# Staggered final output projection in `last_o`, a longer pause before the flips in `late_norm`, and faster background stepping in `up_plain`

A Trainium2 kernel in Tile, reviewed for correctness before it was run.

## The reference

~~~python
import jax, jax.numpy as jnp
from jax import lax
import numpy as np
D_MODEL = 1024
BATCH = 1
SEQ = 1024
DEPTH = 2
GRID_W = 64
CTX_LEN = 256
N_MIXERS = 2
EPS = 1e-6
CHUNK = 128
A_WIDTH = 2 * D_MODEL
A_GROUPS = 8
A_GROUP_DIM = A_WIDTH // A_GROUPS
HEAD_DIM = 64
N_HEADS = D_MODEL // HEAD_DIM
N_KV_HEADS = 4
Q_PER_KV = N_HEADS // N_KV_HEADS
WINDOW = 128
BLOCK = 128
ROPE_THETA = 10000.0
N_FREQ = HEAD_DIM // 4
QKV_DIM = (N_HEADS + 2 * N_KV_HEADS) * HEAD_DIM
FFN_DIM = 2816
CONV_W = 3
N_LAYERS_A = (DEPTH + 1) // 2
N_LAYERS_B = DEPTH // 2
kernel_name = "hybrid_gmlp_swa_convglu_dit"
def rms_norm(x, g):
    xf = x.astype(jnp.float32)
    y = xf * lax.rsqrt(jnp.mean(xf * xf, axis=-1, keepdims=True) + EPS)
    return (y * g.astype(jnp.float32)).astype(x.dtype)
def layer_norm(x, g, b):
    xf = x.astype(jnp.float32)
    mu = jnp.mean(xf, axis=-1, keepdims=True)
    var = jnp.mean(jnp.square(xf - mu), axis=-1, keepdims=True)
    y = (xf - mu) * lax.rsqrt(var + EPS)
    return (y * g.astype(jnp.float32) + b.astype(jnp.float32)).astype(x.dtype)
def modulate(h, shift, scale):
    return h * (1 + scale) + shift
def chunk_mlp(h, w_in, ln_g, ln_b, w_s, b_s, w_out):
    bsz, n_tok, _ = h.shape
    z = jax.nn.gelu(h @ w_in)
    u, v = jnp.split(z, 2, axis=-1)
    v = layer_norm(v, ln_g, ln_b)
    v = v.reshape(bsz, n_tok // CHUNK, CHUNK, A_GROUPS, A_GROUP_DIM)
    s = jnp.einsum('gpq,bnqgc->bnpgc', w_s, v) + b_s.T[None, None, :, :, None]
    return (u * s.reshape(bsz, n_tok, A_WIDTH)) @ w_out
def axial_rope_tables(n_tok):
    ROWS = n_tok // GRID_W
    row = jnp.repeat(jnp.arange(ROWS), GRID_W).astype(jnp.float32)
    col = jnp.tile(jnp.arange(GRID_W), ROWS).astype(jnp.float32)
    inv_freq = ROPE_THETA ** (-(jnp.arange(N_FREQ, dtype=jnp.float32) / N_FREQ))
    ang = jnp.concatenate([row[:, None] * inv_freq, col[:, None] * inv_freq], axis=-1)
    return jnp.cos(ang), jnp.sin(ang)
def apply_rope(x, cos, sin):
    shape = (1, cos.shape[0]) + (1,) * (x.ndim - 3) + (cos.shape[-1],)
    c = cos.reshape(shape).astype(x.dtype)
    s = sin.reshape(shape).astype(x.dtype)
    x1, x2 = jnp.split(x, 2, axis=-1)
    return jnp.concatenate([x1 * c - x2 * s, x2 * c + x1 * s], axis=-1)
def qkv_heads(h, w_qkv, b_qkv):
    bsz, n_tok, _ = h.shape
    qkv = h @ w_qkv + b_qkv
    q, k, v = jnp.split(qkv, [N_HEADS * HEAD_DIM, (N_HEADS + N_KV_HEADS) * HEAD_DIM], axis=-1)
    q = q.reshape(bsz, n_tok, N_KV_HEADS, Q_PER_KV, HEAD_DIM)
    k = k.reshape(bsz, n_tok, N_KV_HEADS, HEAD_DIM)
    v = v.reshape(bsz, n_tok, N_KV_HEADS, HEAD_DIM)
    return q, k, v
def softmax_with_sink(logits, sink):
    sink_col = jnp.broadcast_to(sink.astype(jnp.float32)[None, :, :, None, None], logits.shape[:-1] + (1,))
    p = jax.nn.softmax(jnp.concatenate([logits, sink_col], axis=-1), axis=-1)
    return p[..., :-1]
def window_attention(h, hc, w_qkv, b_qkv, sink, w_o, cos, sin, with_ctx_out):
    bsz, n_tok, _ = h.shape
    scale = HEAD_DIM ** -0.5
    sink = sink.reshape(N_KV_HEADS, Q_PER_KV)
    q, k, v = qkv_heads(h, w_qkv, b_qkv)
    qc, kc, vc = qkv_heads(hc, w_qkv, b_qkv)
    q = apply_rope(q, cos, sin)
    k = apply_rope(k, cos, sin)
    n_blk = n_tok // BLOCK
    band = 3 * BLOCK
    pad = ((0, 0), (BLOCK, BLOCK), (0, 0), (0, 0))
    kp = jnp.pad(k, pad)
    vp = jnp.pad(v, pad)
    qb = jnp.moveaxis(q.reshape(bsz, n_blk, BLOCK, N_KV_HEADS, Q_PER_KV, HEAD_DIM), 1, 0)
    rel = jnp.arange(BLOCK)[:, None] - jnp.arange(band)[None, :] + BLOCK
    in_window = jnp.abs(rel) <= WINDOW
    def one_block(args):
        j, qj = args
        kj = lax.dynamic_slice_in_dim(kp, j * BLOCK, band, axis=1)
        vj = lax.dynamic_slice_in_dim(vp, j * BLOCK, band, axis=1)
        kpos = j * BLOCK - BLOCK + jnp.arange(band)
        valid = in_window & ((kpos >= 0) & (kpos < n_tok))[None, :]
        s_lat = jnp.einsum('bqhgd,bkhd->bhgqk', qj, kj).astype(jnp.float32) * scale
        s_lat = jnp.where(valid, s_lat, -jnp.inf)
        s_ctx = jnp.einsum('bqhgd,bkhd->bhgqk', qj, kc).astype(jnp.float32) * scale
        p = softmax_with_sink(jnp.concatenate([s_lat, s_ctx], axis=-1), sink)
        p_lat = p[..., :band].astype(vj.dtype)
        p_ctx = p[..., band:].astype(vc.dtype)
        return (jnp.einsum('bhgqk,bkhd->bqhgd', p_lat, vj)
                + jnp.einsum('bhgqk,bkhd->bqhgd', p_ctx, vc))
    out = lax.map(one_block, (jnp.arange(n_blk), qb))
    y = jnp.moveaxis(out, 0, 1).reshape(bsz, n_tok, N_HEADS * HEAD_DIM) @ w_o
    if not with_ctx_out:
        return y, None
    s_cc = jnp.einsum('bqhgd,bkhd->bhgqk', qc, kc).astype(jnp.float32) * scale
    p_cc = softmax_with_sink(s_cc, sink).astype(vc.dtype)
    yc = jnp.einsum('bhgqk,bkhd->bqhgd', p_cc, vc).reshape(bsz, hc.shape[1], N_HEADS * HEAD_DIM) @ w_o
    return y, yc
def conv_ffn(h, w_up, conv_w, conv_b, w_down):
    a, b = jnp.split(h @ w_up, 2, axis=-1)
    ap = jnp.pad(a, ((0, 0), (1, 1), (0, 0)))
    a = ap[:, :-2] * conv_w[0] + ap[:, 1:-1] * conv_w[1] + ap[:, 2:] * conv_w[2] + conv_b
    return (jax.nn.gelu(a) * b) @ w_down
def setup_inputs(seed: int = 0) -> dict:
    key = jax.random.key(seed)
    ks = jax.random.split(key, 24)
    n = lambda k, shape: jax.random.normal(k, shape, jnp.float32)
    D, E, F = D_MODEL, A_WIDTH, FFN_DIM
    return {
        "x": n(ks[0], (BATCH, SEQ, D)),
        "c": n(ks[1], (BATCH, D)),
        "ctx": n(ks[2], (BATCH, CTX_LEN, D)),
        "c_ctx": n(ks[3], (D,)),
        "ada_w": n(ks[4], (DEPTH, D, 6 * D)) * (0.5 * D ** -0.5),
        "ada_b": n(ks[5], (DEPTH, 6 * D)) * 0.01,
        "norm_g": 1.0 + 0.05 * n(ks[6], (DEPTH, 4, D)),
        "a_w_in": n(ks[7], (N_LAYERS_A, D, 2 * E)) * D ** -0.5,
        "a_ln_g": 1.0 + 0.05 * n(ks[8], (N_LAYERS_A, E)),
        "a_ln_b": 0.02 * n(ks[9], (N_LAYERS_A, E)),
        "a_w_s": n(ks[10], (N_LAYERS_A, A_GROUPS, CHUNK, CHUNK)) * CHUNK ** -0.5,
        "a_b_s": 1.0 + 0.05 * n(ks[11], (N_LAYERS_A, A_GROUPS, CHUNK)),
        "a_w_out": n(ks[12], (N_LAYERS_A, E, D)) * E ** -0.5,
        "b_w_qkv": n(ks[13], (N_LAYERS_B, D, QKV_DIM)) * D ** -0.5,
        "b_b_qkv": 0.02 * n(ks[14], (N_LAYERS_B, QKV_DIM)),
        "b_sink": n(ks[15], (N_LAYERS_B, N_HEADS)),
        "b_w_o": n(ks[16], (N_LAYERS_B, N_HEADS * HEAD_DIM, D)) * (N_HEADS * HEAD_DIM) ** -0.5,
        "f_w_up": n(ks[17], (DEPTH, D, 2 * F)) * D ** -0.5,
        "f_conv_w": n(ks[18], (DEPTH, CONV_W, F)) * CONV_W ** -0.5,
        "f_conv_b": 0.02 * n(ks[19], (DEPTH, F)),
        "f_w_down": n(ks[20], (DEPTH, F, D)) * F ** -0.5,
    }
def reference(x, c, ctx, c_ctx, ada_w, ada_b, norm_g, a_w_in, a_ln_g, a_ln_b, a_w_s, a_b_s,
              a_w_out, b_w_qkv, b_b_qkv, b_sink, b_w_o, f_w_up, f_conv_w, f_conv_b, f_w_down):
    n_tok = x.shape[1]
    cos, sin = axial_rope_tables(n_tok)
    silu_c = jax.nn.silu(c)
    silu_cc = jax.nn.silu(c_ctx)
    for i in range(DEPTH):
        last = i == DEPTH - 1
        mod_lat = (silu_c @ ada_w[i] + ada_b[i])[:, None, :]
        mod_ctx = (silu_cc @ ada_w[i] + ada_b[i])[None, None, :]
        sh1, sc1, g1, sh2, sc2, g2 = jnp.split(mod_lat, 6, axis=-1)
        csh1, csc1, cg1, csh2, csc2, cg2 = jnp.split(mod_ctx, 6, axis=-1)
        h = modulate(rms_norm(x, norm_g[i, 0]), sh1, sc1)
        hc = modulate(rms_norm(ctx, norm_g[i, 0]), csh1, csc1)
        j = i // N_MIXERS
        if i % N_MIXERS == 0:
            y = chunk_mlp(h, a_w_in[j], a_ln_g[j], a_ln_b[j], a_w_s[j], a_b_s[j], a_w_out[j])
            yc = None if last else chunk_mlp(hc, a_w_in[j], a_ln_g[j], a_ln_b[j], a_w_s[j], a_b_s[j], a_w_out[j])
        else:
            y, yc = window_attention(h, hc, b_w_qkv[j], b_b_qkv[j], b_sink[j], b_w_o[j], cos, sin, not last)
        x = x + g1 * rms_norm(y, norm_g[i, 1])
        if not last:
            ctx = ctx + cg1 * rms_norm(yc, norm_g[i, 1])
        h = modulate(rms_norm(x, norm_g[i, 2]), sh2, sc2)
        x = x + g2 * rms_norm(conv_ffn(h, f_w_up[i], f_conv_w[i], f_conv_b[i], f_w_down[i]), norm_g[i, 3])
        if not last:
            hc = modulate(rms_norm(ctx, norm_g[i, 2]), csh2, csc2)
            ctx = ctx + cg2 * rms_norm(conv_ffn(hc, f_w_up[i], f_conv_w[i], f_conv_b[i], f_w_down[i]), norm_g[i, 3])
    return x
_drawn_inputs = setup_inputs
def setup_inputs(seed=0):
    import zlib
    import numpy as np
    out = dict(_drawn_inputs(seed))
    spreads = {}
    factors = {'a_ln_g': 5.141, 'a_ln_b': 8.0, 'a_b_s': 5.321, 'b_sink': 8.0, 'f_conv_b': 7.998}
    for name, (base, spread) in spreads.items():
        noise = np.random.default_rng([zlib.crc32(name.encode()), seed]).standard_normal(out[name].shape)
        drawn = base * np.exp(spread * noise) if base else spread * noise
        out[name] = __import__('jax').numpy.asarray(drawn.astype(out[name].dtype))
    for name, factor in factors.items():
        out[name] = (out[name] * factor).astype(out[name].dtype)
    return out
~~~

## The kernel before

This version passed the check below.

Parts that the change does not touch are left out, as marked.

~~~python
from contextlib import ExitStack
import numpy as np
import concourse.bass as bass
import concourse.tile as tile
from concourse import mybir
from concourse.masks import make_identity
from concourse._compat import with_exitstack
F32 = mybir.dt.float32
F32R = mybir.dt.float32r
AF = mybir.ActivationFunctionType
ALU = mybir.AluOpType
P = 128
D = 1024
KD = D // P
SEQ = 1024
CTX = 256
E = 2048
FFN = 2816
NF = FFN // P
EPS = 1e-6
BIG = 1.0e30
HD = 64
NH = 16
NKV = 4
FB = 4
# ... lines 26 to 31 left out
):
# ... lines 33 to 45 left out
    V, S, G, T = Engine(nc.vector, "V"), Engine(nc.scalar, "S"), Engine(nc.gpsimd, "G"), Engine(nc.tensor, "T")
    Q = Engine(nc.sync, "Q")
    const = ctx.enter_context(tc.tile_pool(name="const", bufs=1))
    sb = ctx.enter_context(tc.tile_pool(name="sb", bufs=1))
    stage_pool = {}
    def open_pool(name):
        if stage_pool:
            stage_pool.pop("guard").__exit__(None, None, None)
        stage_pool["guard"] = tc.tile_pool(name=name, bufs=1, reuse_waits="tile")
        stage_pool["pool"] = stage_pool["guard"].__enter__()
    open_pool("mix")
    ps = ctx.enter_context(tc.tile_pool(name="ps", bufs=1, space=bass.MemoryType.PSUM))
    dr = ctx.enter_context(tc.tile_pool(name="dr", bufs=1, space=bass.MemoryType.DRAM))
# ... lines 59 to 62 left out
    def t_raw():
        return sb.tile([P, 1024], F32, name=nm("raw"), tag="raw", bufs=3)
    def t_row(dt=F32, shape=(P, 1024)):
        return sb.tile(list(shape), dt, name=nm("row"), tag="row", bufs=10)
    def t_tmp(shape=(P, 648), dt=F32):
        return stage_pool["pool"].tile(list(shape), dt, name=nm("tmp"), tag="tmp", bufs=8)
    def t_big(shape, dt=F32R):
        return stage_pool["pool"].tile(list(shape), dt, name=nm("big"), tag="big", bufs=8)
    def t_act(shape=(P, 2, 644), dt=F32R):
        return stage_pool["pool"].tile(list(shape), dt, name=nm("act"), tag="act", bufs=6)
    def t_y(shape=(P, 5, 1024), dt=F32):
        return stage_pool["pool"].tile(list(shape), dt, name=nm("y"), tag="y", bufs=1)
    def t_acc():
        return stage_pool["pool"].tile([P, 1024], F32, name=nm("acc"), tag="acc", bufs=2)
    def t_gate():
        return sb.tile([P, 1024], F32, name=nm("gate"), tag="gate", bufs=2)
    def t_sm(w=2):
        return sb.tile([P, w], F32, name=nm("sm"), tag="sm", bufs=24)
    def t_w(tag, dt=F32R, shape=(P, 1024)):
        return sb.tile(list(shape), dt, name=nm(tag), tag=tag, bufs=4)
    def psA(shape=(P, 2, 512)):
        return ps.tile(list(shape), F32, name=nm("psA"), tag="psA", bufs=2)
    def psB(shape=(P, 512)):
        return ps.tile(list(shape), F32, name=nm("psB"), tag="psB", bufs=4)
# ... lines 87 to 95 left out
    def w_rows(w, row, col):
        return wsplit(w[row:row + 2 * P, col:col + 512].rearrange("(k p) n -> p k n", p=P), 2)
    def mm3(p, wh, wl, xh, xl, first, last):
        T.matmul(p, wh, xh, start=first, stop=False)
        T.matmul(p, wh, xl, start=False, stop=False)
        T.matmul(p, wl, xh, start=False, stop=last)
    vec = lambda v: v.rearrange("(k p) -> k p", p=P)
    def load_rows(dviews):
        R = sum(v.shape[0] for v in dviews)
# ... lines 105 to 110 left out
    def cols_of(rows, R, name, wide=False):
        p = psA((P, P)) if wide else psB((P, P))
        T.transpose(out=p[:, :R], in_=rows[:R, :], identity=ident[:R, :R])
        cols = const.tile([P, R], F32, name=name)
        V.tensor_copy(cols, p[:, :R])
        return cols
    ident = const.tile([P, P], F32, name="ident")
    make_identity(nc, ident)
    ones_r = const.tile([P, P], F32R, name="ones")
# ... lines 120 to 123 left out
    mhalf = const.tile([P, 1], F32, name="mhalf")
    G.memset(mhalf, -0.5)
    mone = const.tile([P, 2], F32, name="mone")
    G.memset(mone, -1.0)
    rstT = const.tile([P, 96], F32, name="rstT")
    modc = const.tile([P, 8, 2, 8], F32, name="modc")
# ... lines 130 to 155 left out
    def ada_gate(l, m, streams, accs, own):
# ... lines 157 to 159 left out
        for s, acc in zip(streams, accs):
# ... lines 161 to 166 left out
            for h in range(2):
                hs = slice(h * 512, (h + 1) * 512)
                p = (psA if own else psB)((P, 512))
                T.matmul(p, ones_r, hi[:, hs], start=True, stop=False)
                T.matmul(p, ones_r, lo[:, hs], start=False, stop=True)
                V.tensor_tensor(out=g[:, hs], in0=p, in1=bb[:, hs], op=ALU.add)
            V.tensor_tensor(out=g, in0=g, in1=ng, op=ALU.mult)
            gates[(l, m, s)] = g
        yield
    def ada_cols(l, m, streams, accs, wide=False):
        for s, acc in zip(streams, accs):
            if (l, m) == (0, 0):
                p = psB()
                for k in range(KD):
                    T.matmul(p[:, k:k + 1], acc[:, k * P:(k + 1) * P], ones[:, 0:1], start=True, stop=True)
                finish_cols(l, m, s, p[:, 0:KD], slice(0, KD))
                continue
            tot = t_sm(KD)
            pw = psA((P, KD, P)) if wide else None
            for q in range(2):
                p = pw[:, 4 * q:4 * q + 4, :] if wide else psB((P, 4, P))
                for k in range(4):
                    kk = 4 * q + k
                    T.transpose(out=p[:, k, :], in_=acc[:, kk * P:(kk + 1) * P], identity=ident)
                V.tensor_reduce(out=tot[:, 4 * q:4 * q + 4], in_=p, op=ALU.add, axis=mybir.AxisListType.X)
            finish_cols(l, m, s, tot, slice(0, KD))
            if wide:
                yield
        yield
    def ada_steps(l, m, streams, own=False):
        accs = [(t_gate if own else t_acc)() for _ in streams]
        yield from ada_sums(l, m, streams, accs)
        yield from (ada_gate(l, m, streams, accs, own) if m in (2, 5) else ada_cols(l, m, streams, accs))
    gates = {}
    def chain(*gens):
        for g in gens:
# ... lines 203 to 206 left out
    xs = [None] + [dr.tile([10 * P, D], F32, name=f"xs{i}") for i in range(1, 4)]
    xT = [dr.tile([P, KD, 10 * P], F32, name=f"xT{i}") for i in range(4)]
    vscr = [dr.tile([5 * P, E], F32, name=f"vscr{i}") for i in range(2)]
    qscr = dr.tile([SEQ, 2 * D], F32, name="qscr")
    qraw = dr.tile([3, P, 512], F32, name="qraw")
    oscr = dr.tile([P, KD, 2, SEQ], F32, name="oscr")
    actd = dr.tile([NF, P, SEQ + CTX], F32, name="actd")
    woscr = dr.tile([2, KD, P, 2, 512], F32, name="woscr")
# ... lines 215 to 219 left out
    def rstd_of(src, spare=None):
        if spare is None:
            junk = t_tmp((P, 1024), mybir.dt.bfloat16)
        else:
# ... lines 224 to 231 left out
    def normed(src, dst, spare=None):
        r = rstd_of(src, spare)
        G.tensor_scalar(out=dst, in0=src, scalar1=r, scalar2=0.0, op0=ALU.mult, op1=ALU.add)
    def flip(stage, t, xn, wide=False, mod=None):
        xt = t_row(shape=(P, KD, P))
        pw = psA((P, KD, P)) if wide else None
        pq = [pw[:, 4 * q:4 * q + 4, :] if wide else psB((P, 4, P)) for q in range(2)]
        for k in range(KD):
            T.transpose(out=pq[k // 4][:, k % 4, :], in_=xn[:, k * P:(k + 1) * P], identity=ident)
        for k in range(KD if mod else 0):
            gg, sh = (mod_cols(mod[0], m, 0 if t < 8 else 1)[:, k:k + 1] for m in (mod[1] + 1, mod[1]))
            if k % 2:
                V.tensor_scalar(out=xt[:, k, :], in0=pq[k // 4][:, k % 4, :], scalar1=gg, scalar2=sh,
                                op0=ALU.mult, op1=ALU.add)
            else:
                S.activation(xt[:, k, :], pq[k // 4][:, k % 4, :], AF.Identity, bias=sh, scale=gg)
        for q in range(0 if mod else 2):
            S.copy(xt[:, 4 * q:4 * q + 4, :], pq[q])
        S.dma_start(xT[stage][:, :, t * P:(t + 1) * P], xt)
        return xt
    def hk(hb, z, k):
        if (z, k // 2) not in hb:
            hb[z, k // 2] = t_big((P, 2, 648))
        return hb[z, k // 2][:, k % 2, :]
# ... lines 256 to 285 left out
    def up_cols(p, w, hb, c0, hw, halves=(0, 1)):
        wh, wl = w
        for k in range(KD):
            for i, (a, z) in enumerate(((wh, 0), (wh, 1), (wl, 0))):
                b = hk(hb, z, k)
                for h in halves:
                    T.matmul(p[:, h, :hw], a[:, k, :], b[:, c0 + h * hw:c0 + (h + 1) * hw],
                             start=(k == 0 and i == 0), stop=(k == KD - 1 and i == 2))
    def wo_steps():
        for k in range(KD):
            raw = t_raw()
            Q.dma_start(raw, w_o[0, k * P:(k + 1) * P, :])
            hi, lo = t_row(F32R), t_row(F32R)
            S.copy(hi, raw)
            V.tensor_sub(lo, raw, hi)
            for z, (w, eng) in enumerate(((hi, S), (lo, G))):
                eng.dma_start(woscr[:, k, :, z, :].rearrange("h p n -> p h n"),
                              w.bitcast(F32).rearrange("p (h n) -> p h n", h=2))
            yield
    active, mode = [], {"wide": False}
    def tick():
        for gen in list(active):
            if next(gen, 1):
                active.remove(gen)
    def flushes(wide=False):
        while active:
            mode["wide"] = wide
            tick()
            mode["wide"] = False
            yield
    def gated(p, gate, y, part, junk):
        ss = t_sm(1)
        S.activation(junk, p, AF.Square, accum_out=ss)
        V.tensor_tensor(out=y, in0=p, in1=gate, op=ALU.mult)
        G.tensor_scalar(out=ss, in0=ss, scalar1=1.0 / D, scalar2=part, op0=ALU.mult, op1=ALU.add)
        return ss
    def late_norm(stage, t, banks, gate, mod, on_flip):
        xr = t_row()
        Q.dma_start(xr, src_row(stage, t))
        y = t_row()
        ss = EPS
        for h in range(2):
            hs = slice(h * 512, (h + 1) * 512)
            ss = gated(banks[h], gate[:, hs], y[:, hs], ss, y.bitcast(mybir.dt.bfloat16)[:, 1024 * h:1024 * h + 512])
        yield 0
        r = t_sm(1)
        G.tensor_tensor(out=r, in0=ss, in1=mhalf, op=ALU.pow)
        V.scalar_tensor_tensor(out=xr, in0=y, scalar=r, in1=xr, op0=ALU.mult, op1=ALU.add)
        yield 0
        normed(xr, y, y)
        S.dma_start(xs[stage + 1][t * P:(t + 1) * P, :], xr)
        yield 0
        xt = flip(stage + 1, t, y, mode["wide"], mod)
        on_flip(t, xt)
    def post_norm(stage, t, y, gate, on_flip=None, spare=None, mod=None, own=False):
        xr = t_row()
        Q.dma_start(xr, src_row(stage, t))
        r = rstd_of(y, t_row() if own else None)
        yield 0
        z = t_row() if spare and not own else y
        scaled = V.scalar_tensor_tensor(out=z, in0=y, scalar=r, in1=gate, op0=ALU.mult, op1=ALU.mult)
        y = z
        if stage != 2:
            tc.keep_in_program_order(scaled)
        V.tensor_tensor(out=xr, in0=xr, in1=y, op=ALU.add)
        yield 0
        normed(xr, y, y if spare else None)
        S.dma_start(xs[stage + 1][t * P:(t + 1) * P, :], xr)
        yield 0
        yield 0
        xt = flip(stage + 1, t, y, mode["wide"], mod)
        if on_flip:
            on_flip(t, xt)
    def lazy_y():
        box = []
        def y():
            if not box:
                box.append(t_y())
            return box[0]
        return y
    def down_group(w, f0, nf, acts, joff, y, first, order, last=None, build=iter(()), mids=(), own={}):
        units = {}
        def get(h, u):
            if (h, u) not in units:
                n = min(2, nf - 2 * u)
                units[(h, u)] = w_rows(w, (f0 + 2 * u) * P, h * 512)
            return units[(h, u)]
        part = {}
        def mms(h, i, fs):
            if (h, i) not in part:
                part[(h, i)] = psB()
            j = joff[i]
            for f in fs:
                wh, wl = get(h, f // 2)
                ah, al = acts[f // 2]
                mm3(part[(h, i)], ah[:, f % 2, j:j + P], al[:, f % 2, j:j + P], wh[:, f % 2, :], wl[:, f % 2, :],
                    f == 0, f == nf - 1)
        def one(h, i, f0=0):
            mms(h, i, range(f0, nf))
            p = part.pop((h, i))
            hs = slice(h * 512, (h + 1) * 512)
            yv = y()[:, i, hs]
            if first:
                S.copy(yv, p)
            else:
                V.tensor_tensor(out=own[i][:, hs] if i in own else yv, in0=p, in1=yv, op=ALU.add)
        lead = {i: nf - 2 for i in order[:3]} if last is not None else {}
        step(build)
        if mids:
# ... lines 395 to 404 left out
        if own:
            seq = [(0, i) for i in order[:3]] + [(1, i) for i in order] + [(0, i) for i in order[3:]]
        for n, (h, i) in enumerate(seq):
            if n and h < seq[n - 1][0]:
                units.clear()
            one(h, i, lead.get(i, 0) if h == 0 else 0)
            step(build)
            if last is not None:
                last(i, i not in [j for _, j in seq[n + 1:]])
    def finisher(stage, tiles, y, gate, order, on_flip=None, mod=None, own={}):
        def last(i, whole):
            t = tiles[i]
            if mod:
                for pn in held:
                    next(pn, None)
            elif whole:
                tick()
            if not whole:
                return
            pn = post_norm(stage, t, own.get(i, y()[:, i, :]), gate(t), on_flip, mod is not None, mod, i in own)
            next(pn)
            if not mod:
                active.append(pn)
                return
            held.append(pn)
            if len(held) > 3:
                active.append(pn)
            if i in own:
                next(pn)
        held = []
        return last
    LAT, MIX = [0, 1, 2, 3, 4], [5, 6, 7, 8, 9]
# ... lines 437 to 441 left out
    class AdaBlock:
# ... lines 443 to 471 left out
        def finish(self):
            k0, nk = self.k0, self.nk
            p = pts[k0][:, 1, 256:256 + 2 * nk]
            for s in (1, 0):
                finish_cols(0, s, 0, p[:, s * nk:(s + 1) * nk], slice(k0, k0 + nk))
    raws, w0, pts, tms = {}, {}, {}, {}
    def w_load(u, nb=0):
        raws[nb, u] = t_raw()
        Q.dma_start(raws[nb, u].rearrange("p (a b) -> p a b", a=2),
                    w_in[0][u * 256:u * 256 + 2 * P, E + nb * 512:E + nb * 512 + 512]
                    .rearrange("(k p) n -> p k n", p=P))
    def w_hi(u, nb=0):
        hi, lo = t_w("wh"), t_w("wl")
        w0[nb, u] = (hi.rearrange("p (a b) -> p a b", a=2), lo.rearrange("p (a b) -> p a b", a=2))
        S.copy(hi, raws[nb, u])
# ... lines 487 to 510 left out
    def cols_in(rows, R, name):
        p = psA((P, P))[:, :R]
        T.transpose(out=p, in_=rows[:R, :], identity=ident[:R, :R])
        cl = const.tile([P, R], F32, name=name)
# ... lines 515 to 658 left out
    def gmlp(si, hb, tiles, gate, extra, between, pre_last, on_flip=None, head=None, order=(0, 1, 2, 3, 4), mod=None):
        st = const.tile([P, 5, 24], F32, name=nm("st"))
# ... lines 661 to 771 left out
        group(3, finisher(0, tiles, y, gate, order, on_flip, mod, own), pre_last(),
              (lambda: s_part(14, True), lambda: s_part(15, True)), own)
    def ffn(l, stage, hb, W, nb, tiles, joff, gate, extra, pre_last, n_extra=1):
        hw, nbh = W // 2, 1 if nb <= 512 else 2
        bw = nb // nbh
# ... lines 777 to 821 left out
    COMBOS = ("a11", "s2", "s1", "s3", "a12", "a22", "s4")
# ... lines 823 to 825 left out
    def weights(l, f, out, plain):
# ... lines 827 to 830 left out
        def pair(*parts):
            hi, lo = t_w("wh"), t_w("wl")
            o = 0
            for src, names in parts:
                n = src.shape[-1]
                split_into((hi[:, o:o + n], lo[:, o:o + n]), src)
                for i, name in enumerate(names):
                    a = o + i * 512
                    out[name] = [t[:, a:a + 512].rearrange("p (k n) -> p k n", n=P) for t in (hi, lo)]
# ... lines 840 to 862 left out
    def lat_ffn(l, stage, n0, halos, gate, between, steady, ctx=None, after=None):
# ... lines 864 to 869 left out
        HL = {}
        for n in COMBOS:
            for c in range(2):
                HL[n, c] = [pool.tile([P, 2, 512 + off[n]], F32R, name=nm("cmb"), tag="cmb%d_%d%s%d" % (l, z, n, c),
                                      bufs=1) for z in range(2)]
        keep = pool.tile([P, NF], F32, name=nm("keep"), tag="keep", bufs=1)
        def t_s():
            return pool.tile([P, 512], F32, name=nm("s"), tag="s", bufs=2)
        A21 = [t_row(F32R, (P, 2, 2, 256)) for c in range(2)] if n0 else None
        def combine(g):
            for c in range(2):
# ... lines 881 to 887 left out
                def put(n, src):
                    o = off[n] + g * 256
                    split_into([HL[n, c][z][:, :, o:o + 256] for z in range(2)], src)
                if ctx is not None:
                    lo, hi = (0, 4) if g == 0 else (0, 1)
                    for q in range(2):
# ... lines 894 to 919 left out
        def edge(xt):
            for q, n in enumerate(("a11", "a12")):
                for c in range(2):
                    both = xt[:, 4 * q + 2 * c:4 * q + 2 * c + 2, 0:1].to_broadcast([P, 2, 2])
# ... lines 924 to 926 left out
        def conv_gate(f, a, N, b, where):
# ... lines 928 to 930 left out
            V.scalar_tensor_tensor(out=c, in0=a[:, 2:2 + N], scalar=cw[:, 2 * NF + f:2 * NF + f + 1], in1=c,
                                   op0=ALU.mult, op1=ALU.add)
            def rest():
                S.activation(c, c, AF.Gelu_apprx_tanh)
                cv = c.rearrange("p (h n) -> p h n", n=256) if len(b.shape) == 3 else c
                V.tensor_tensor(out=cv, in0=cv, in1=b, op=ALU.mult)
                Q.dma_start(actd[f, :, where:where + N], c)
            late.append(rest)
            if len(b.shape) == 3 or N < 512:
                run_late()
# ... lines 941 to 944 left out
        def next_weights(nxt):
            W = ahead.pop("W")
            if nxt is None:
                return W, iter(())
            ahead["W"] = {}
            return W, weights(l, nxt[0], ahead["W"], nxt[1] in ("plain", "ctx"))
        def up_ctx(f, nxt, fill):
            W, more = next_weights(nxt)
            banks = [psB() for _ in range(2)]
            for bank, names in zip(banks, (("b11", "b21"), ("b12", "b22"))):
                for q in range(2):
                    for k in range(4):
                        wh, wl = (W[names[q]][z][:, k, :] for z in range(2))
                        mm3(bank[:, 0:CTX], wh, wl, cx[0, q][:, k, :], cx[1, q][:, k, :],
                            q == 0 and k == 0, q == 1 and k == 3)
                if bank is banks[0]:
                    a = t_row(shape=(P, 1028))
                    for e in (0, 1 + CTX):
                        G.memset(a[:, e:e + 1], 0.0)
                    S.copy(a[:, 1:1 + CTX], bank[:, 0:CTX])
                step(more)
                step(fill)
            step(more, 9)
            conv_gate(f, a, CTX, banks[1][:, 0:CTX], SEQ)
        def up_plain(f, nxt, fill):
            W, more = next_weights(nxt)
            X, X2, pY = psB(), psB(), psA()
            Y, Y2 = pY[:, 0, :], pY[:, 1, :]
            for pair_, half in ((("b11", "b21"), X), (("b12", "b22"), Y)):
                for q in range(2):
                    for k in range(4):
                        wh, wl = (W[pair_[q]][z][:, k, :] for z in range(2))
                        c, kk = k // 2, k % 2
                        first = HL["a11" if q == 0 else "a12", c]
                        second = [A21[c][:, z] for z in range(2)] if q == 0 else [t[:, :, 0:256] for t in HL["a22", c]]
                        lead = 2 if half is X else 0
                        for out, src, lo, n in ((half[:, 0:256 + lead], first, 2 - lead, 256 + lead),
                                                ((X2 if half is X else Y2)[:, 0:256], second, 0, 256)):
                            st, sp = q == 0 and k == 0, q == 1 and k == 3
                            xh, xl = (t[:, kk, lo:lo + n] for t in src)
                            T.matmul(out, wh, xh, start=st, stop=False, skip_group_check=True)
                            T.matmul(out, wh, xl, start=False, stop=False, skip_group_check=True)
                            T.matmul(out, wl, xh, start=False, stop=sp, skip_group_check=True)
                    step(fill)
                    step(more)
                if half is X:
                    a = t_row(shape=(P, 1028))
                    G.memset(a[:, 0:1], 0.0)
                    S.copy(a[:, 1:257], X[:, 2:258])
                    S.copy(a[:, 513:514], X[:, 1:2])
                    S.copy(a[:, 257:513], X2[:, 0:256])
                    G.tensor_copy(keep[:, f:f + 1], a[:, 512:513])
            step(more, 9)
            conv_gate(f, a, 512, pY[:, :, 0:256], 0)
        def up(f, groups, nxt):
            W, more = next_weights(nxt)
            ng = len(groups)
            n = 256 * ng
            c0 = 256 * groups[0]
            def product(bank, a, b, fresh):
                for k in range(4):
                    wh, wl = (W[b][z][:, k, :] for z in range(2))
                    lo = c0 + off[a]
                    xh, xl = (HL[a, k // 2][z][:, k % 2, lo:lo + n] for z in range(2))
                    out = bank[:, 0:n]
                    T.matmul(out, wh, xh, start=fresh and k == 0, stop=False, skip_group_check=True)
                    T.matmul(out, wh, xl, start=False, stop=False, skip_group_check=True)
                    T.matmul(out, wl, xh, start=False, stop=k == 3, skip_group_check=True)
            N = 512 * ng
            def halves(t):
                return t.rearrange("p (g h n) -> p g h n", h=2, n=256)
            def wide(t):
                return t.rearrange("p (g n) -> p g n", n=256)
            X, Y, Z = psB(), psB(), psB()
            step(more)
            product(X, "a11", "b11", True)
            s1 = t_s()[:, 0:n]
            S.copy(s1, X[:, 0:n])
            product(Y, "s2", "t2", True)
            b = t_row()[:, 0:N]
# ... lines 1025 to 1053 left out
        halfs = [(f, "g1") for f in range(n0)]
        jobs = [(f, "ctx") for f in range(NF if ctx is not None else 0)] + [(f, "plain") for f in range(n0)]
        for n, f in enumerate(range(n0, NF)):
            jobs.append((f, "full"))
            if n % 3 == 2 and halfs:
                jobs.append(halfs.pop(0))
        ahead["W"] = {} if ctx is None else ctx["W"]
        first = weights(l, jobs[0][0], ahead["W"], True)
        if ctx is not None:
            fill = chain(between, combine(0), combine(1))
        else:
            for _ in combine(0):
                step(between)
            while not halos:
                step(between)
            edge(halos[0])
            step(first, 9)
            fill = chain(between, combine(1))
        for (f, how), nxt in zip(jobs, jobs[1:] + [None]):
            if how != "full" and how != "g1":
                (up_ctx if how == "ctx" else up_plain)(f, nxt, fill)
                continue
            if fill is not None:
                step(fill, 100)
                fill = None
            up(f, [1] if how == "g1" else [0, 1], nxt)
            step(steady)
# ... lines 1081 to 1085 left out
        KEEP = 5
        if ctx is not None:
            extra = chain(*[sums_of(pool, sums, 1, m, streams)
                            for m, streams in ((0, (0, 1)), (1, (0, 1)), (3, (0,)), (4, (0,)))])
        else:
            extra = iter(())
        def act_hl(k, own):
            raw = t_raw()
            Q.dma_start(raw, actd[k, :, 0:SEQ])
            hl = [t_w("w" + z) if own else pool.tile([P, 1024], F32R, name=nm("a" + z), tag="a" + z, bufs=7 if ctx is None else 6)
# ... lines 1096 to 1098 left out
        def finish(t, h, p, part):
            hs = slice(h * 512, (h + 1) * 512)
            junk = pool.tile([P, 512], mybir.dt.bfloat16, name=nm("junk"), tag="junk", bufs=2)
            if h == 0:
                ys[t] = pool.tile([P, 1024], F32, name=nm("y"), tag="y%d" % t, bufs=1)
            return gated(p, gate(t)[:, hs], ys[t][:, hs], part, junk)
        parts, hls = {}, {}
        for h in range(2):
            pair = [psA() for _ in range(2)]
            banks = [pair[i // 2][:, i % 2, :] for i in range(4)] + [psB() for _ in range(4)]
            ws = {}
            def step_(n, i):
                (ah, al), (wh, wl) = hls[ks[n]], ws[n]
                tk = slice(i * P, (i + 1) * P)
                mm3(banks[i], ah[:, tk], al[:, tk], wh, wl, n == 0, n == NF - 1)
            def fetch(n):
                if h == 0 or n >= KEEP:
                    hls[ks[n]] = act_hl(ks[n], h == 0 and n < 2)
                if n % 2 == 0:
                    raw = t_raw()
                    for j in range(2):
                        Q.dma_start(raw[:, j * 512:(j + 1) * 512],
                                    w_down[l][ks[n + j] * P:(ks[n + j] + 1) * P, h * 512:(h + 1) * 512])
                    hi, lo = t_w("wh"), t_w("wl")
                    split_into((hi, lo), raw)
                    for j in range(2):
                        ws[n + j] = hi[:, j * 512:(j + 1) * 512], lo[:, j * 512:(j + 1) * 512]
            nk = NF - (2, 6 if ctx is None else 5)[h]
            if h == 1:
                ks.reverse()
# ... lines 1129 to 1136 left out
            for i in range(8):
                for n in range(nk, NF):
                    step_(n, i)
                if h == 0:
                    parts[i] = finish(i, 0, banks[i], EPS)
                    continue
                ss = finish(i, 1, banks[i], parts[i])
                if ctx is not None:
                    active.append(lat_tail(stage, i, ys[i], ss))
                    tick()
# ... lines 1147 to 1159 left out
    def sums_of(pool, sums, l, m, streams):
        accs = [pool.tile([P, 1024], F32, name=nm("dacc"), tag="dacc%d%d" % (m, s), bufs=1) for s in streams]
        yield from ada_sums(l, m, streams, accs,
                            lambda: pool.tile([P, 1024], F32, name=nm("araw"), tag="araw", bufs=2))
        sums.append((m, streams, accs))
    def lat_tail(stage, t, y, ss):
# ... lines 1166 to 1175 left out
        flip(stage + 1, t, y, True)
    def ctx_down(l, stage, gate, cols, after):
        banks = [[psB() for h in range(2)] for i in range(2)]
        ac, build_h = {}, None
# ... lines 1180 to 1293 left out
    def qkv_post(t, blk, w):
        if blk == 2:
# ... lines 1296 to 1304 left out
            VV = hold["VV"]
# ... lines 1306 to 1318 left out
    def run_post(n=1):
        for _ in range(n):
# ... lines 1321 to 1324 left out
            for fn in old:
                fn()
    def qkv(hb, tiles, extra, after, park):
        blks = (2, 0, 1)
        nxt = w_rows(w_qkv[0], 0, 2 * 512)
# ... lines 1330 to 1364 left out
    KH, KL = {}, {}
# ... lines 1366 to 1421 left out
    maskw = const.tile([P, 640], F32, name="mask")
# ... lines 1423 to 1428 left out
    NM = 24
    snk = const.tile([P, NH], F32, name="snk")
    Q.dma_start(snk, sink_in[0].partition_broadcast(P))
    nsnk = const.tile([P, NH], F32, name="nsnk")
    V.tensor_scalar(out=nsnk, in0=snk, scalar1=-1.0, scalar2=None, op0=ALU.mult)
    pairs = [(j, g, pr) for j in range(8) for g in range(4) for pr in range(2)]
    HEAD = 2
# ... lines 1436 to 1448 left out
    def att_a(j, g, pr):
        k0, kts = geo[j]
        NL, NK = (len(kts) - 2) * P, len(kts) * P
# ... lines 1452 to 1490 left out
    VV = hold["VV"]
    def att_b(j, g, pr):
# ... lines 1493 to 1503 left out
        at[(j, g, pr)] = (PTh, PTl)
    orow, last_rows = {}, {}
    def att_c(j, g, pr):
        kts = geo[j][1]
        nk = len(kts)
        if merged(j, g, pr):
            kts = kts[-2:] + kts[:-2]
        if j not in orow:
            orow[j] = t_row(shape=(P, KD, P))
        o = orow[j]
# ... lines 1514 to 1524 left out
        if g == 3 and pr == 1:
            oh, ol_ = t_row(F32R, (P, KD, P)), t_row(F32R, (P, KD, P))
            S.copy(oh, o)
            V.tensor_sub(ol_, o, oh)
            if j >= 6:
                last_rows[j] = (oh, ol_)
                return
            cs = slice(j * P, (j + 1) * P)
            S.dma_start(oscr[:, :, 0, cs], oh.bitcast(F32))
            Q.dma_start(oscr[:, :, 1, cs], ol_.bitcast(F32))
    def o_steps(tiles):
        nt = len(tiles)
        ys = [t_acc() for n in range(nt)]
        kper = 2 if nt < 3 else 1
        cols0, wd = tiles[0] * P, nt * P
        wts, ocs = {}, {}
        def load(i):
            if i >= 2 * KD:
                return
            h, k = divmod(i, KD)
            w = t_w("wh", F32R, (P, 2, 512))
            Q.dma_start(w.bitcast(F32), woscr[h, k])
            wts[i] = w
            if k % kper == 0:
                oc = sb.tile([P, kper, 2, wd], F32R, name=nm("oc"), tag="raw", bufs=3)
# ... lines 1550 to 1555 left out
        for h in range(2):
            pacc = psA()
            for k in range(KD):
                load(h * KD + k + 2)
                w, oc = wts.pop(h * KD + k), ocs.pop(h * KD + k)
                for i in range(nt):
                    hs = slice(i * P, (i + 1) * P)
                    mm3(pacc[:, i, :], oc[:, 0, hs], oc[:, 1, hs], w[:, 0], w[:, 1],
                        k == 0, k == KD - 1)
                yield
            for i in range(nt):
                S.copy(ys[i][:, h * 512:(h + 1) * 512], pacc[:, i, :])
        for i in range(nt):
            active.append(post_norm(2, tiles[i], ys[i], gates[(1, 2, 0)], on_flip=on4, mod=(1, 3)))
            yield
    halos = []
    def on4(t, xt):
        if t == 4:
            halos.append(xt)
    LB, LC, LO = 2, 3, 2
    og = chain(*[o_steps(b) for b in ([0, 1], [2, 3], [4, 5])])
# ... lines 1577 to 1582 left out
        return max([lo + n for a, b, lo, n in sched if b <= i], default=0)
    n_pairs = len(pairs)
    for i in range(n_pairs + LC):
        if i < n_pairs:
            j, g, pr = pairs[i]
            if j < 7 and pr == 1 and g in (1, 3):
                q_load(j + 1, g // 2)
            if pr == 1 and 1 < i < n_pairs - 1:
                q_prep(*pairs[i + 1][:2])
            if i >= HEAD:
                att_a(j, g, pr)
            if j + 2 < 8:
                if g == 0 and pr == 1:
                    prep_k(j + 2)
                if g == 2 and pr == 0:
                    build_k(j + 2)
        if i in (21, 24, 27):
            t = 5 + (i - 21) // 3
            w = t_raw()[:, 0:512]
            Q.dma_start(w, qraw[t - 5])
            qkv_post(t, 1, w)
        if i in (23, 26, 29):
            run_post()
        if LB <= i < n_pairs + LB:
            att_b(*pairs[i - LB])
        if LC <= i:
            att_c(*pairs[i - LC])
        while done < o_target(i):
            step(og)
            done += 1
        tick()
    while next(og, 1) is None:
        tick()
    def last_o():
        tiles = sorted(last_rows)
        acc = [psA() for _ in range(2)]
        for k in range(KD):
            raw = t_raw()
            Q.dma_start(raw, w_o[0, k * P:(k + 1) * P, :])
            hi, lo = t_w("wh"), t_w("wl")
            S.copy(hi, raw)
            V.tensor_sub(lo, raw, hi)
            for i, t in enumerate(tiles):
                oh, ol_ = last_rows[t]
                for h in range(2):
                    hs = slice(h * 512, (h + 1) * 512)
                    mm3(acc[h][:, i, :], oh[:, k, :], ol_[:, k, :], hi[:, hs], lo[:, hs], k == 0, k == KD - 1)
            tick()
            yield
        for i, t in enumerate(tiles):
            active.append(late_norm(2, t, [acc[h][:, i, :] for h in range(2)], gates[(1, 2, 0)], (1, 3), on4))
            yield
    tick()
    lat_ffn(1, 3, 5, halos, gate_of(1, 5), chain(last_o(), flushes(True)), ada_steps(1, 5, (0,), True))
    stage_pool["guard"].__exit__(None, None, None)
_INS = ['x', 'c', 'ctx', 'c_ctx', 'ada_w', 'ada_b', 'norm_g', 'a_w_in', 'a_ln_g', 'a_ln_b', 'a_w_s', 'a_b_s',
        'a_w_out', 'b_w_qkv', 'b_b_qkv', 'b_sink', 'b_w_o', 'f_w_up', 'f_conv_w', 'f_conv_b', 'f_w_down']
_OUTS = [((1, 1024, 1024), 'float32')]
def _rope_table():
    n_freq = HD // 4
    pos = np.arange(SEQ)
    inv = (np.float32(10000.0) ** (-(np.arange(n_freq, dtype=np.float32) / np.float32(n_freq)))).astype(np.float32)
    row = (pos // 64).astype(np.float32)
    col = (pos % 64).astype(np.float32)
    ang = np.concatenate([row[:, None] * inv, col[:, None] * inv], axis=-1).astype(np.float32)
    cos, sin = np.cos(ang), np.sin(ang)
    sc = np.float32(-(HD ** -0.5))
    return np.ascontiguousarray(np.concatenate([cos, sin, cos * sc, sin * sc], axis=-1).astype(np.float32))
def kernel(**inputs):
    import numpy as _np
    import concourse.bacc as _bacc
    import concourse.tile as _tile
    from concourse import mybir as _mybir
    from concourse.bass_utils import run_bass_kernel_spmd as _run
    nc = _bacc.Bacc("TRN2", target_bir_lowering=False, num_devices=1, dynamic_dma_scratch_size=2048)
    arrays, args = {}, []
    data = {name: _np.ascontiguousarray(inputs[name]) for name in _INS}
    data["rope"] = _rope_table()
    for name in _INS + ["rope"]:
        a = data[name]
        arrays[f"in_{name}_dram"] = a
        args.append(nc.dram_tensor(f"in_{name}_dram", a.shape, _mybir.dt.from_np(a.dtype), kind="ExternalInput").ap())
    for i, (shape, dtype) in enumerate(_OUTS):
        dt = _mybir.dt.from_np(_np.dtype(dtype))
        args.append(nc.dram_tensor(f"out_{i}_dram", shape, dt, kind="ExternalOutput").ap())
    with _tile.TileContext(nc) as tc:
        hybrid_kernel(tc, *args)
# ... lines 1670 to 1673 left out
~~~

## The change

The output projection of the last two attention tiles is skewed, so that the second tile's matmuls trail the first's by two weight blocks. The weight blocks are kept in `ws` until both tiles have used them. `late_norm` gains a `rest` count that puts two extra steps between the normalisation and the transposes, so TensorE does not stall on the vector work. `up_plain` advances its background generator twice per step in the second half, to make room for the longer sequence.

~~~diff
--- before.py
+++ after.py
@@ -318,9 +318,9 @@
         S.activation(junk, p, AF.Square, accum_out=ss)
         V.tensor_tensor(out=y, in0=p, in1=gate, op=ALU.mult)
         G.tensor_scalar(out=ss, in0=ss, scalar1=1.0 / D, scalar2=part, op0=ALU.mult, op1=ALU.add)
         return ss
-    def late_norm(stage, t, banks, gate, mod, on_flip):
+    def late_norm(stage, t, banks, gate, mod, on_flip, rest=0):
         xr = t_row()
         Q.dma_start(xr, src_row(stage, t))
         y = t_row()
         ss = EPS
@@ -333,9 +333,10 @@
         V.scalar_tensor_tensor(out=xr, in0=y, scalar=r, in1=xr, op0=ALU.mult, op1=ALU.add)
         yield 0
         normed(xr, y, y)
         S.dma_start(xs[stage + 1][t * P:(t + 1) * P, :], xr)
-        yield 0
+        for _ in range(1 + rest):
+            yield 0
         xt = flip(stage + 1, t, y, mode["wide"], mod)
         on_flip(t, xt)
     def post_norm(stage, t, y, gate, on_flip=None, spare=None, mod=None, own=False):
         xr = t_row()
@@ -984,9 +985,9 @@
                             xh, xl = (t[:, kk, lo:lo + n] for t in src)
                             T.matmul(out, wh, xh, start=st, stop=False, skip_group_check=True)
                             T.matmul(out, wh, xl, start=False, stop=False, skip_group_check=True)
                             T.matmul(out, wl, xh, start=False, stop=sp, skip_group_check=True)
-                    step(fill)
+                    step(fill, 2 if half is Y else 1)
                     step(more)
                 if half is X:
                     a = t_row(shape=(P, 1028))
                     G.memset(a[:, 0:1], 0.0)
@@ -1615,23 +1616,30 @@
         tick()
     def last_o():
         tiles = sorted(last_rows)
         acc = [psA() for _ in range(2)]
-        for k in range(KD):
-            raw = t_raw()
-            Q.dma_start(raw, w_o[0, k * P:(k + 1) * P, :])
-            hi, lo = t_w("wh"), t_w("wl")
-            S.copy(hi, raw)
-            V.tensor_sub(lo, raw, hi)
-            for i, t in enumerate(tiles):
-                oh, ol_ = last_rows[t]
-                for h in range(2):
-                    hs = slice(h * 512, (h + 1) * 512)
-                    mm3(acc[h][:, i, :], oh[:, k, :], ol_[:, k, :], hi[:, hs], lo[:, hs], k == 0, k == KD - 1)
-            tick()
+        ws = {}
+        def tile_mm(i, k):
+            if not 0 <= k < KD:
+                return
+            oh, ol_ = last_rows[tiles[i]]
+            for h in range(2):
+                hs = slice(h * 512, (h + 1) * 512)
+                mm3(acc[h][:, i, :], oh[:, k, :], ol_[:, k, :], ws[k][0][:, hs], ws[k][1][:, hs], k == 0, k == KD - 1)
+        for k in range(KD + 2):
+            if k < KD:
+                raw = t_raw()
+                Q.dma_start(raw, w_o[0, k * P:(k + 1) * P, :])
+                ws[k] = t_w("wh"), t_w("wl")
+                S.copy(ws[k][0], raw)
+                V.tensor_sub(ws[k][1], raw, ws[k][0])
+            tile_mm(0, k)
+            tile_mm(1, k - 2)
+            if k < KD:
+                tick()
             yield
         for i, t in enumerate(tiles):
-            active.append(late_norm(2, t, [acc[h][:, i, :] for h in range(2)], gates[(1, 2, 0)], (1, 3), on4))
+            active.append(late_norm(2, t, [acc[h][:, i, :] for h in range(2)], gates[(1, 2, 0)], (1, 3), on4, 2))
             yield
     tick()
     lat_ffn(1, 3, 5, halos, gate_of(1, 5), chain(last_o(), flushes(True)), ada_steps(1, 5, (0,), True))
     stage_pool["guard"].__exit__(None, None, None)
~~~

## The check

The check is the build for the chip, then a run in the instruction-level simulator with its race detector on. The run must end, and the outputs must be finite and agree with the reference within bounds. The ways it can end:

A. it passes
B. a data race: two accesses to the same memory (SBUF, PSUM or DRAM) that nothing orders, a PSUM bank conflict among them
C. a semaphore race: a wait that different increments can meet, or an increment or clear that is not ordered with a wait and can change what the wait sees
D. deadlock or hang: instructions wait on each other for ever, whether the build finds the cycle, the simulator stops, or the run times out
E. NaN or inf turns up in an output or on the way
F. wrong values: finite, but they differ from the reference by more than the check allows
G. a read of memory that was never written or still holds another tile's data, or an access out of bounds
H. the build refuses the kernel: no space, an operand or instruction that the hardware rules do not allow, or a check of the builder such as low-precision accumulation
I. the chip stops the program with an error

## The review, before the run

**Loop bounds and accumulation.** `for k in range(KD + 2)` gives k = 0..9. Tile 0 multiplies at k = 0..7 and tile 1 at k − 2 = 0..7. `if not 0 <= k < KD: return` removes the ends, so `ws[k]` is always filled before it is read. Each accumulator still gets eight `mm3` groups in k order, with start at `k == 0` and stop at `k == KD - 1`. The products and their order per bank are unchanged, so the sums are the same.

**PSUM banks of `acc`.** `psA` is [P, 2, 512] fp32, so `acc[h][:, i, :]` is one whole 2 KiB bank. Tile 1's first matmul now comes while tile 0's group is open. The Trainium skill's PSUM page says a start clears only the bank it writes, so tile 0's partial sums survive. The old loop also held four groups open.

**`wh`/`wl`, four slots each.** When `ws[k]` is written, blocks k−1 and k−2 are still needed, so `last_o` alone holds three. `weights` uses the same tags. A plain job appears to need two slots (four 512-column blocks in 1024-column tiles), and two more are prefetched.
- If `last_o` is still loading when `step(first, 9)` runs, program order asks for 2 + 3 = 5.
- That is not a cycle: `tile_mm(1, k-2)` needs only `ws[k-2]`, its tile's `oh` and `ol_`, its own bank and the previous matmul there. It never needs `ws[k]`, so it can run early and free a slot.
- The loads still occur at between-steps 1..8, as before. Relative to the weight tiles they come at the same place or earlier, because `step(fill, 2 ...)` only speeds them up.

**`psA`, two slots.** Both are held by `acc` until `gated` reads them. That first read moves from between-step 11 to 13. `pY` in the first `up_plain` may be traced before it. `pY` then waits for `gated`, which needs `acc`, rows and the gate, and nothing from `pY`. The flips come later in the tag. Each `pw` takes one slot and is freed by its reads into `xt`, so two flips in one tick can hold a slot each or take turns.

**Row slots, ten.** When `late_norm` starts, the four `last_rows` tiles have had their last reader. What remains includes `A21` (2), `xr`/`y` for two tiles (4), `up_plain`'s own rows and the two `xt`. The two extra yields keep `y` longer, but `a` is released by the convolution without needing a flip.

**Generator counts.** `last_o` goes from 10 to 12 yields, and each late norm takes six ticks instead of four. The late norms are appended after the last `tick()` in `last_o`, so only `flushes(True)` advances them and `mode["wide"]` is still true at the flip. `yield 0` keeps them in `active`. `flushes` runs until that list is empty, and only then does the chain reach `combine(1)`. Reads of `xT` are therefore traced after both flips.

**The halo loop.** `while not halos: step(between)` needs tile 4's flip. Its ticks are the eight at `k < KD`, at the same steps as before, and `post_norm` needs five in all, some already spent. It cannot spin.

**Leftover fill.** `up_plain` takes six fill steps instead of four. `step(fill, 100)` still drains the rest before the first full job. If layer 0 has plain jobs, its chain is merely advanced sooner in the same order.

**Buffers and orders.** `raw` is released by the copy and the subtraction. `ws` is a Python dictionary, so a slot's life is set by its accessors. All accesses go through tiles, so Tile emits the waits. No new tile, dtype or shape appears, so space and operand rules are as before. The bf16 `junk` alias inside `y` is untouched.

**Least trust.** The `wh`/`wl` budget while `last_o` overlaps `weights`. It is safe only if the trailing matmuls may be scheduled ahead of a blocked load. The yields of `combine(0)`, which decide whether the overlap happens, are not shown.

Chances: A 86, B 1, C 1, D 8, E 1, F 1, G 1, H 1, I 0.

Forecast: A

## The result

The version passed the check. It also gave the right result on a Trainium2 chip.

## Which parts matter

Each of these was run through the same check:

- the change without its part at lines 337 to 337 (from `yield 0`) of the kernel before: passed the check
- the change without its part at lines 1619 to 1633 (from `for k in range(KD):`) of the kernel before: passed the check

## Why

Three things could have broken: the sums in `last_o`, the slots the skewed loop holds for longer, and the point at which the late flips are issued.

**Sums.** The loop is now `for k in range(KD + 2)`, with `tile_mm(0, k)` and `tile_mm(1, k - 2)`. The guard `if not 0 <= k < KD: return` leaves k = 0..7 for each tile. Every accumulator still gets its eight `mm3` groups in order, starting at `k == 0` and stopping at `k == KD - 1`.

Each `acc[h][:, i, :]` is 512 fp32, one whole bank. Tile 1 therefore opens its group while tile 0's is open without touching tile 0's bits. The Trainium skill's page on PSUM says a start clears only the bank it writes, on the quadrants it writes.

A bound of `KD + 1` would have dropped tile 1's last weight block and its stop (not run).

**Weight slots.** When `ws[k]` is written, `ws[k-1]` and `ws[k-2]` still have a reader to come, so `last_o` needs three of the four slots of `wh` and of `wl`. In code order the write of `ws[k]` stands before `tile_mm(1, k - 2)`, the last reader of `ws[k-2]`. With three slots free the write never waits on that later reader. With two it would, and only moving the trailing matmuls ahead could save it (not run).

`weights` shares these tags, and a second chain runs through `psA`:
- `acc` holds both `psA` slots until `gated` has read them.
- If `pY` of an early `up_plain` comes before that in code, its write waits for `gated`, later in code.
- Until then the Y half's weights stay pinned in `wh` and `wl`, where a later `ws[k]` may want a slot.

One thing limits this. The loads still fall on the first eight steps of `last_o`, as before. `step(fill, 2 if half is Y else 1)` gives six background steps per plain job instead of four.

**Late norms.** `last_o` does not tick after its `append` calls, so in the code as printed `flushes(True)` advances the late norms. `for _ in range(1 + rest): yield 0` with `rest` = 2 makes six ticks instead of four. `while active:` has no fixed count, so `flushes` cannot end before both flips are issued, and `mode["wide"]` is true when they are. A flush of four fixed rounds would have let `combine(1)` be issued first (not run).

The whole chain before `combine(1)` grows from 8 + 2 + 4 = 14 steps to 10 + 2 + 6 = 18. Five plain jobs now supply 30 steps instead of 20, and `step(fill, 100)` drains the rest before the first full job.

**What the runs decide.** The full change passes. So does the change without the longer pause, so the skewed loop does not need that pause to be right. The second run takes out lines 1619 to 1633, which hold both the old loop and the `late_norm` call that gains the argument 2. It therefore ran the old loop without the pause and with the doubled background steps, and it passed. The longer pause with the old loop was not run.

**Not settled.** `step(fill, 2 ...)` was not removed by itself. The yields of `combine(0)` and the slot use of `weights` are in omitted lines. So it is not known whether the loads of `last_o` really overlap the up-projection weights, or how many slots were spare.

## On a chip

A simulator pass alone leaves open what only the silicon shows; the Trainium skill's page on PSUM says two engines in one bank and quadrant at once give an error status and mostly wrong data, without arbitration; the check looks for such conflicts, but in the simulator. For this version the stated chip run gave the right result. No timing is shown, so nothing here says whether the skew saves time.

## The review in hindsight

The forecast was right. The deciding step was counting the skewed loop: eight `mm3` groups per accumulator, three live weight blocks against four slots, loads "at between-steps 1..8, as before". The count of six ticks, with `flushes` looping until its list is empty, closed the late norms.

One gap: the review judged the pools separately. It said `gated` needs "nothing from `pY`". That holds directly, but while `pY` waits for `acc`, the Y half's weights stay in `wh` and `wl`, which any remaining loads of `last_o` also use. The call `T.matmul(out, wh, xh, ...)` into `pY`, beside `ws[k] = t_w("wh"), t_w("wl")`, shows this link. What limits it is that all loads end within eight background steps; the review cited that fact for another point, not for this link.

## What to carry to other kernels

When one consumer is made to trail another by n blocks, count n + 1 live blocks against the tag's slots, then add every other user of the same tag. Follow a wait across pools: a held PSUM slot can delay matmuls that hold weight slots. When a generator gains yields, check that whoever drives it loops until it is finished or steps it enough times. For skewed accumulation groups, check that each has its own bank and that its start and stop follow its own index.
